# A change to a kernel

A Trainium2 kernel in raw Bass. Each change is traced through the code before it is run; then its result is given, and at the end why.

## The inputs

From the reference program:

~~~python
D_MODEL = 1024
BATCH = 1
SEQ = 512
DEPTH = 2
GLA_HEADS = 4
GLA_DK = 64
GLA_DV = 128
GLA_GATE_RANK = 16
GLA_GATE_TEMP = 16.0
GLA_CHUNK = 64
NSA_HEADS = 8
NSA_KV_GROUPS = 2
NSA_HPG = NSA_HEADS // NSA_KV_GROUPS
NSA_DH = 64
NSA_CMP_BLOCK = 32
NSA_CMP_STRIDE = 16
NSA_CMP_HIDDEN = 128
NSA_SEL_BLOCK = 64
NSA_TOPN = 16
NSA_WINDOW = 512
NSA_QBLOCK = 128
NSA_BRANCHES = 3
SGU_WIDTH = 2 * D_MODEL
SGU_GROUPS = 8
SGU_CHUNK = 128
FFN_HIDDEN = 4 * D_MODEL
NORM_EPS = 1e-6
NEG_BIG = -1e30
POS_BIG = 1e30
EVEN_PROJ_SIZES = (GLA_HEADS * GLA_DK, GLA_HEADS * GLA_DK, GLA_HEADS * GLA_DV, GLA_GATE_RANK, GLA_HEADS * GLA_DV, NSA_HEADS * NSA_DH, NSA_KV_GROUPS * NSA_DH, NSA_KV_GROUPS * NSA_DH, NSA_KV_GROUPS * NSA_DH, NSA_KV_GROUPS * NSA_DH, NSA_KV_GROUPS * NSA_DH, NSA_KV_GROUPS * NSA_DH, NSA_HEADS * NSA_BRANCHES)
EVEN_PROJ_WIDTH = sum(EVEN_PROJ_SIZES)
EVEN_MIX_WIDTH = GLA_HEADS * GLA_DV + NSA_HEADS * NSA_DH
DEPTH_2 = 1
HEAD_DIM = 64
N_HEADS_B = 4
def setup_inputs(seed=0):
    out = dict(first_inputs(seed))
    for name, value in second_inputs(seed + 1).items():
        if name != "x":
            out[name + "_2"] = value
    return out
def setup_inputs(seed=0):
    import zlib
    import numpy as np
    out = dict(_drawn_inputs(seed))
    spreads = {}
    factors = {'nsa_gate_b': 4.701,
     'o_ln_g': 3.8,
     'o_ln_b': 8.0,
     'b_ada_2': 6.216,
     'norm_mix_2': 8.0,
     'norm_ffn_2': 8.0,
     'norm_final_2': 2.781}
    for name, (base, spread) in spreads.items():
        noise = np.random.default_rng([zlib.crc32(name.encode()), seed]).standard_normal(out[name].shape)
        drawn = base * np.exp(spread * noise) if base else spread * noise
        out[name] = jnp.asarray(drawn.astype(out[name].dtype))
    for name, factor in factors.items():
        out[name] = (out[name] * factor).astype(out[name].dtype)
    return out
~~~

## The kernel

This version passes the check below. Parts that the changes do not touch are left out, as marked.

~~~python
from contextlib import ExitStack
import numpy as np
import concourse.bass as bass
from concourse import mybir
F32 = mybir.dt.float32
F32R = mybir.dt.float32r
I32 = mybir.dt.int32
ALU = mybir.AluOpType
ACT = mybir.ActivationFunctionType
AX = mybir.AxisListType
P = 128
SEQ, D = 512, 1024
NT = SEQ // P
# ... lines 14 to 17 left out
HD = 64
GQ, GK, GV, GLR, GR, NQ, KC = 0, 256, 512, 1024, 1040, 1552, 2064
KS, VS, KW, VW, NG = 2320, 2448, 2576, 2704, 2832
GLA_HEADS, CH = 4, 64
# ... lines 22 to 33 left out
        self.engine, self.semaphore, self.n = engine, semaphore, 0
# ... lines 35 to 64 left out
def program(nc, A, out):
    S, N_TILES, N_UNITS = plan()
# ... lines 67 to 81 left out
    with ctx:
# ... lines 83 to 127 left out
        W_, M_, R_, E_, X_, Y_ = 0, 4, 20, 24, 34, 66
# ... lines 129 to 138 left out
        e_t = place("e_t", [P, 8, SEQ], Y_)
# ... lines 140 to 142 left out
        o_gla = place("o_gla", [P, 4, SEQ], Y_ + 36)
        g_v = place("g_v", [P, NT, 512], Y_ + 44)
        v_sw = place("v_sw", [P, NT, 4, HD], Y_ + 52)
# ... lines 146 to 154 left out
        v_cmp = place("v_cmp", [P, NT, 2, HD], W_)
# ... lines 156 to 159 left out
        am = place("am", [P, 2, 2, P], E_ + 8)
        cum = place("cum", [P, 2, SEQ], M_)
        t1 = place("t1", [P, 2, SEQ], M_ + 4)
        state = place("state", [P, 2, 8, P], M_ + 8)
        gn_square = place("gn_square", [P, 4, SEQ], M_ + 8)
# ... lines 165 to 168 left out
        cmp_w2 = place("cmp_w2", [P, 2, HD], R_ + 1.5)
# ... lines 170 to 215 left out
        ps = ctx.enter_context(nc.psum_tensor("ps", [P, 8, 512], F32))
# ... lines 217 to 238 left out
        gla_a, gla_am, gla_ket, gla_ds, gla_s, gla_o, gla_oe = (sem(x) for x in (
            "gla_a", "gla_am", "gla_ket", "gla_ds", "gla_s", "gla_o", "gla_oe"))
        gn_sq, gn_mm, gn_ms, gn_rs, gn_spread, gn_done = (sem(x) for x in (
            "gn_sq", "gn_mm", "gn_ms", "gn_rs", "gn_spread", "gn_done"))
# ... lines 243 to 257 left out
        h_ready, gate_used, y_value, y_hi_ready, cmp_loaded, cmp_x_ready, cmp_step = (sem(x) for x in (
            "h_ready", "gate_used", "y_value", "y_hi_ready", "cmp_loaded", "cmp_x_ready", "cmp_step"))
# ... lines 260 to 298 left out
        def e_unit(x):
            return {1: (1, 0), 2: (0, 1)}.get(x, divmod(x, 2))
# ... lines 301 to 354 left out
        def _(sp):
# ... lines 356 to 447 left out
            ends = [(t, slice(0, D)) for t in range(3)] + [(3, slice(0, D // 2)), (3, slice(D // 2, D))]
# ... lines 449 to 453 left out
        def _(pool):
# ... lines 455 to 475 left out
            chain.link(nc.gpsimd.affine_select(out=gla_mask[:, CH:P], in_=gla_mask[:, CH:P], compare_op=ALU.is_ge,
                                               fill=0.0, base=-CH, pattern=[[0, CH]], channel_multiplier=1))
            nc.gpsimd.memset(am[:, :, :, :], 0.0)
# ... lines 479 to 488 left out
            nc.gpsimd.memset(keep[:, 0:SEQ:CH], 0.0).then_inc(e_masks, 1)
            pool.wait_ge(cmp_mm, 1)
            nc.gpsimd.memset(v_cmp[:, :, :, :], 0.0).then_inc(e_masks, 1)
            for hd in range(GLA_HEADS):
                pool.wait_ge(bank_free, 4 + DENSE_E + hd + 1)
                pool.wait_ge(gn_done, hd + 1)
                nc.gpsimd.tensor_tensor(o_gla[:, hd, :], o_gla[:, hd, :], e_t[:, 4 + hd, :], ALU.mult).then_inc(gla_value, 1)
# ... lines 496 to 541 left out
        def _(act):
            chain = Chain(act, act_chain)
            def split_hi(n, slot, arrived, used):
# ... lines 545 to 547 left out
                nc.scalar.activation(w_hi[:, slot, :], w_raw[:, slot, :], ACT.Copy).then_inc(w_hi_ready, 1)
# ... lines 549 to 572 left out
            def square_m(t, e, src, dst):
                c = e % 16
                return nc.scalar.activation(dst, src, ACT.Square, scale=1.0 / 32.0, accum_out=ss[:, c:c + 1])
# ... lines 576 to 583 left out
            def first_hi():
                for k in range(DK):
                    act.wait_ge(xt_done, k + 1)
                    nc.scalar.activation(x_hi[:, k, :], ps[:, k, :], ACT.Copy, scale=col_gain[:, 0, k:k + 1]).then_inc(x_hi_ready, 1)
            def turned_hi(p, a):
                for k in range(DK):
# ... lines 590 to 596 left out
                    elif p >= 4:
                        value = work[:, k // 2 % 2, 0:256]
                        chain.link(nc.scalar.activation(value, src, ACT.Identity, scale=gain, bias=col_bias[:, p - 4, k:k + 1]))
                        nc.scalar.activation(dst, value, ACT.Copy).then_inc(x_hi_ready, 1)
                    else:
                        nc.scalar.activation(dst, src, ACT.Copy, scale=gain).then_inc(x_hi_ready, 1)
# ... lines 603 to 606 left out
            def post(pass_no, e, partial, h_before, p):
# ... lines 608 to 620 left out
                def head_split_hi(i):
                    act.wait_ge(w_loaded[(n + i) % 2], loaded(n + i))
                    nc.scalar.activation(head_hi[p, i][:, :], w_raw[:, (n + i) % 2, :], ACT.Copy).then_inc(w_hi_ready, 1)
# ... lines 624 to 641 left out
            def copy_sum(pass_no):
                for t in range(NT):
                    act.wait_ge(mm_done, sum_done(pass_no, t))
                    nc.scalar.activation(m[:, t, :], bank_pair(t), ACT.Copy).then_inc(acc_free, 1)
# ... lines 646 to 661 left out
            nc.scalar.activation(small[:, 0:1], h[:, 0, 0:1], ACT.Copy).then_inc(bank_free, 4)
# ... lines 663 to 669 left out
            cload(w_gate[HD:HD + RANK, :], A["gla_w_gate"][0], e_loaded)
# ... lines 671 to 674 left out
            def take_in(x):
# ... lines 676 to 679 left out
                if name == "small" and f == 0:
                    o = nc.scalar.activation(f_row[HD:P, :], src[HD:P, :], ACT.Copy)
                elif name == "small":
                    turned_gates = src[:, 0:NT * 32].rearrange("p (t c) -> p t c", t=NT)
                    o = nc.scalar.activation(branch_gate[:, :, :], turned_gates[:, :, 32 - NG_COLS:32], ACT.Copy)
                elif name == "gq":
                    o = nc.scalar.activation(e_t[:, f, :], src, ACT.Copy, scale=HD ** -0.5)
                elif name == "gk":
                    o = nc.scalar.activation(e_t[:, 2 + f, :], src, ACT.Copy)
                elif name in ("gv0", "gv1"):
                    c = 256 * (name == "gv1")
                    o = nc.scalar.activation(g_v[:, 2 * f:2 * f + 2, c:c + 256], src.rearrange("p (t c) -> p t c", t=2), ACT.Copy)
                elif name == "kc":
                    for g in range(2):
                        lo = ps[g * HD:(g + 1) * HD, bank_, :]
                        nc.scalar.activation(x_c[0:HD, 2 * f + g, :], lo, ACT.Copy)
                        o = nc.scalar.activation(x_c[HD:P, 2 * f + g, 0:SEQ - 1], lo[:, 1:SEQ], ACT.Copy)
                elif name in ("nq0", "nq1"):
                    for z in range(2):
                        r = slice(z * HD, (z + 1) * HD)
                        nc.scalar.activation(nq_s[r, 4 * (name == "nq1") + 2 * f + z, :], ps[r, bank_, :], ACT.Copy,
                                             scale=HD ** -0.5).then_inc(heads_hi, 1)
                    return
                elif name == "ks_kw":
                    if f == 0:
                        act.wait_ge(gla_mm, 2)
                    for g in range(2):
                        r, other = slice(g * HD, (g + 1) * HD), slice((1 - g) * HD, (2 - g) * HD)
                        nc.scalar.activation(key_hi[f][g][r, :], ps[r, bank_, :], ACT.Copy).then_inc(heads_hi, 1)
                        nc.scalar.activation(key_hi[f][g][other, :], ps[r, bank_, :], ACT.Copy).then_inc(heads_hi, 1)
                    return
                else:
                    if f == 0:
                        act.wait_ge(bank_free, 4 + 18)
                    o = nc.scalar.activation(v_sw[:, 2 * f:2 * f + 2, :, :], src.rearrange("p (t x d) -> p t x d", t=2, x=4),
                                             ACT.Copy)
                o.then_inc(bank_free, 1)
            def gate_logs():
                for b_ in range(2):
                    act.wait_ge(gla_mm, b_ + 1)
                    chain.link(nc.scalar.activation(cum[:, b_, :], ps[:, 6 + b_, :], ACT.Identity, bias=b_gate[:, b_:b_ + 1]))
                    chain.link(nc.scalar.activation(t1[:, b_, :], cum[:, b_, :], ACT.Abs))
                    chain.link(nc.scalar.activation(t1[:, b_, :], t1[:, b_, :], ACT.Exp, scale=-1.0))
                for b_ in range(2):
                    nc.scalar.activation(t1[:, b_, :], t1[:, b_, :], ACT.Ln, bias=1.0).then_inc(gla_pre, 1)
            def decays():
                for b_ in range(2):
                    act.wait_ge(gla_log, b_ + 1)
                    nc.scalar.activation(chunk_decay[:, b_, :], cum[:, b_, CH - 1:SEQ:CH], ACT.Exp)
                    chain.link(nc.scalar.activation(t1[:, b_, :], cum[:, b_, :], ACT.Exp))
                    nc.scalar.activation(cum[:, b_, :], cum[:, b_, :], ACT.Exp, scale=-1.0)
                    nc.scalar.activation(k_end[:, b_, :], k_end[:, b_, :], ACT.Exp).then_inc(gla_exp, 1)
            def keep_k_end(v):
                act.wait_ge(gla_am, v + 1)
                nc.scalar.activation(k_end_t[:, v % 2, :], ps[:, 3, P:2 * P], ACT.Copy).then_inc(gla_ket, 1)
            def keep_o(v):
                b_, t = divmod(v, 4)
                act.wait_ge(gla_o, v + 1)
                if v == 0:
                    act.wait_ge(cmp_x_ready, 2)
                if v == 4:
                    act.wait_ge(cmp_x_ready, 4)
                nc.scalar.activation(o_gla[:, 2 * b_:2 * b_ + 2, t * P:(t + 1) * P],
                                     ps[:, 3:5, 3 * P:4 * P], ACT.Copy).then_inc(gla_oe, 1)
            def cmp_exp(w):
                act.wait_ge(cmp_less, w + 1)
                part = cmp_p[:, 4 * w:4 * w + 4, :, :]
                nc.scalar.activation(part, part, ACT.Exp).then_inc(cmp_exped, 1)
            def cmp_keep(w):
                act.wait_ge(cmp_turned, w + 1)
                nc.scalar.activation(cmp_pt[:, 4 * w:4 * w + 4, :], ps[:, 7, :].rearrange("p (h q) -> p h q", h=4),
                                     ACT.Copy).then_inc(cmp_kept, 1)
            def cmp_copy(w):
# ... lines 753 to 763 stand in the diff
            def in_between(x):
                if x == 1:
                    gate_logs()
                if x == 4:
                    decays()
                if x == 5:
                    act.wait_ge(gates_added, 1)
                    nc.scalar.activation(branch_gate[:, :, :], branch_gate[:, :, :], ACT.Sigmoid).then_inc(gates_added, 1)
                    act.wait_ge(e_masks, 1)
                if 7 <= x < 15:
                    keep_k_end(x - 7)
                if x == 12:
                    act.wait_ge(cmp_mm, 1)
                    nc.scalar.activation(cmp_hid[:, :, 0:CMP_N], ps[:, 7, 0:4 * CMP_N].rearrange("p (c n) -> p c n", c=4),
                                         ACT.Gelu_apprx_tanh).then_inc(cmp_act, 1)
                if x == 13:
                    act.wait_ge(e_masks, 2)
                    act.wait_ge(cmp_mm, 2)
                    nc.scalar.activation(k_cmp[:, :, :], ps[:, 7, 128:192].rearrange("p (g c) -> p g c", g=2), ACT.Copy)
                    for t in range(NT):
                        r = slice(32 * t, 32 * t + 32)
                        o = nc.scalar.activation(v_cmp[r, t, :, :], ps[r, 7, 192:320].rearrange("p (g c) -> p g c", g=2), ACT.Copy)
                    o.then_inc(cmp_act, 1)
                if x == 14:
                    cmp_copy(0)
# ... lines 789 to 798 stand in the diff
                if x == 18:
                    cmp_keep(1)
            st = S["e_in"]
            for x in range(DENSE_E):
                if x == 1:
                    split_hi(2, 0, loaded(2), 1)
                elif x % 2 == 0 and x > 2:
                    n = x // 2 + 1
                    split_hi(n, n % 2, loaded(n), x)
                ahead_of(x)
                take_in(x)
                in_between(x)
            def n_stat(u):
                return att_stat[:, u % 2, :]
            def n_exp(u, z):
                it, t, half = N_UNITS_E[u]
                nk = P * (t + 1)
                act.wait_ge(n_maxed, 2 * u + z + 1)
                if u >= 2:
                    act.wait_ge(n_turned, 2 * (u - 2) + z + 1)
                nc.scalar.activation(n_prob[:, u % 2, z, 0:nk], ps[:, 2 * (u % 2) + z, 0:nk], ACT.Exp, scale=-1.0,
                                     bias=n_stat(u)[:, z:z + 1], accum_out=n_stat(u)[:, 2 + z:3 + z]).then_inc(n_exped, 1)
            def n_copy(u, z):
                it, t, half = N_UNITS_E[u]
                nk = P * (t + 1)
                act.wait_ge(n_turned, 2 * u + z + 1)
                if u >= 3:
                    act.wait_ge(n_valued, 2 * ((u - 3) // 2) + z + 1)
                nc.scalar.activation(n_prob_t[u % 3][:, z, 0:nk], ps[:, 4 + 2 * z, 0:nk], ACT.Copy).then_inc(n_copied, 1)
            def take_r(x):
                act.wait_ge(mm_done, x + 1)
                nc.scalar.activation(e_t[:, 4 + x - DENSE_E, :], ps[:, 7, :], ACT.Tanh, scale=0.5).then_inc(r_tanh, 1)
            def gla_high(hd):
                act.wait_ge(gla_value, hd + 1)
                nc.scalar.activation(gla_hi[:, hd, :], o_gla[:, hd, :], ACT.Copy).then_inc(gla_hi_ready, 1)
            def split_hi_part(n, part):
                if part == 0:
                    act.wait_ge(w_loaded[n % 2], loaded(n))
                    act.wait_ge(mm_done, 2 * (n - 1))
                c = slice(part * TILE // 2, (part + 1) * TILE // 2)
                o = nc.scalar.activation(w_hi[:, n % 2, c], w_raw[:, n % 2, c], ACT.Copy)
# ... lines 840 to 858 left out
            for hd in range(GLA_HEADS):
# ... lines 860 to 900 left out
            def y_high(f):
                act.wait_ge(y_value, f + 1)
                nc.scalar.activation(y_hi[:, f, :], work[:, f % 2, :], ACT.Copy).then_inc(y_hi_ready, 1)
# ... lines 904 to 908 left out
            for i in range(st.count):
# ... lines 910 to 915 left out
                if i == 2:
                    for half in range(2):
                        act.wait_ge(ws_mm, half + 1)
                        nc.scalar.activation(w_st[:, 4 * half:4 * half + 4, :].rearrange("p g t -> p (g t)"),
                                             ps[:, 4 + half, :], ACT.Copy).then_inc(ws_copied, 1)
                if i == 4:
                    for half in range(2):
                        act.wait_ge(ws_mm, half + 3)
                        nc.scalar.activation(w_sum[:, 4 * half:4 * half + 4, :].rearrange("p g t -> p (g t)"),
                                             ps[:, 6 + half, :], ACT.Copy).then_inc(ws_copied, 1)
# ... lines 926 to 939 left out
            for i in range(6):
                if i > 1:
                    split_next(st, i, 0, i // 2)
                for f in range(2):
# ... lines 944 to 952 left out
                    nc.scalar.activation(dst, src, ACT.Copy, scale=HD ** -0.5 if u < 6 else 1.0).then_inc(bank_free, 1)
            def copy_v(name, i, q, it, first_col):
                st = S[name]
                split_next(st, i, q, it)
                for f in range(2):
                    act.wait_ge(mm_done, st.done + 2 * i + f + 1)
                    nc.scalar.activation(v_ab[:, 2 * f:2 * f + 2, first_col:first_col + 256],
                                         ps[:, (st.unit + 2 * i + f) % 4, :].rearrange("p (t c) -> p t c", t=2),
                                         ACT.Copy).then_inc(bank_free, 1)
            copy_v("s_va", 0, 0, 0, 0)
            def keep_far(x):
# ... lines 964 to 967 left out
                nc.scalar.activation(s_prob[:, x % 2, :].rearrange("p (r j) -> p r j", r=4),
                                     ps[:, (st.unit + 2 + x) % 4, :].rearrange("p (j r) -> p r j", r=4),
                                     ACT.Copy).then_inc(bank_free, 1)
            def take_far(x):
                act.wait_ge(far_turned, x + 1)
                nc.scalar.activation(v_ab[:, :, 256 + P * x:256 + P * (x + 1)],
                                     ps[:, 4 + x, :].rearrange("p (r c) -> p r c", r=4), ACT.Copy).then_inc(far_ready, 1)
# ... lines 975 to 992 left out
            def copy_turned(u):
# ... lines 994 to 999 left out
                nc.scalar.activation(s_prob_t[:, s, 0:n], ps[:, 2 + s, 0:n], ACT.Copy).then_inc(a_copied, 1)
            def take_filled(j):
# ... lines 1002 to 1011 left out
                elif name == "s_qkb":
                    nc.scalar.activation(q_kb[:, 2 * i + f, :], src, ACT.Copy,
                                         scale=HD ** -0.5 if i == 0 else 1.0).then_inc(bank_free, 1)
                elif kind == "straight":
                    nc.scalar.activation(v_ab[:, 2 * f:2 * f + 2, 768:1024], src.rearrange("p (t c) -> p t c", t=2),
                                         ACT.Copy).then_inc(bank_free, 1)
# ... lines 1018 to 1055 left out
            for f in range(DK):
                act.wait_ge(y_value, 16 + f + 1)
                nc.scalar.activation(mg_hi[:, f, :], gate_of(f), ACT.Copy).then_inc(y_hi_ready, 1)
# ... lines 1059 to 1089 left out
            first, second = slice(0, D // 2), slice(D // 2, D)
# ... lines 1091 to 1097 left out
        def _(dve):
# ... lines 1099 to 1210 left out
            def gate_sums():
                dve.wait_ge(e_masks, 1)
                for b_ in range(2):
                    dve.wait_ge(gla_pre, b_ + 1)
                    chain.link(nc.vector.tensor_scalar(cum[:, b_, :], cum[:, b_, :], 0.0, None, ALU.min))
                    chain.link(nc.vector.tensor_tensor(cum[:, b_, :], cum[:, b_, :], t1[:, b_, :], ALU.subtract))
                    chain.link(nc.vector.tensor_scalar(cum[:, b_, :], cum[:, b_, :], 1.0 / 16.0, None, ALU.mult))
                    chain.link(nc.vector.tensor_tensor_scan(cum[:, b_, :], keep[:, :], cum[:, b_, :], 0.0,
                                                            ALU.mult, ALU.add))
                    c3 = cum[:, b_, :].rearrange("p (n c) -> p n c", c=CH)
                    nc.vector.tensor_tensor(k_end[:, b_, :].rearrange("p (n c) -> p n c", c=CH),
                                            c3[:, :, CH - 1:CH].broadcast_to([P, 8, CH]), c3,
                                            ALU.subtract).then_inc(gla_log, 1)
            def decayed():
                dve.wait_ge(bank_free, 4 + 6)
                for b_ in range(2):
                    dve.wait_ge(gla_exp, b_ + 1)
                    nc.vector.tensor_tensor(e_t[:, b_, :], e_t[:, b_, :], t1[:, b_, :], ALU.mult)
                    chain.link(nc.vector.tensor_tensor(k_end[:, b_, :], k_end[:, b_, :], e_t[:, 2 + b_, :], ALU.mult))
                    nc.vector.tensor_tensor(e_t[:, 2 + b_, :], e_t[:, 2 + b_, :], cum[:, b_, :], ALU.mult).then_inc(gla_ops, 1)
            def cmp_blocks(step):
                x, part = divmod(step, 2)
                if step >= 2:
                    dve.wait_ge(cmp_step, step - 1)
                for g in range(2):
                    src = x_c[:, 2 * x + g, :].rearrange("p (c s) -> p s c", s=CMP_STRIDE)
                    o = nc.vector.tensor_tensor(
                        cmp_x[:, step % 2, :, g, :], src[:, 0:CMP_STRIDE:2, part:part + CMP_N],
                        cmp_pos[:, x, 8 * part:8 * part + 8].unsqueeze(2).broadcast_to([P, 8, CMP_N]), ALU.add)
                o.then_inc(cmp_x_ready, 1)
            def keep_causal(v):
                dve.wait_ge(gla_a, v + 1)
                if v >= 2:
                    dve.wait_ge(gla_o, v - 1)
                for j in range(2):
                    o = nc.vector.copy_predicated(am[:, v % 2, j, :], gla_mask[:, :].bitcast(I32),
                                                  ps[:, 3 + j, 0:P])
                o.then_inc(gla_am, 1)
            def next_states(v):
                b_, t = divmod(v, 4)
                dve.wait_ge(gla_ds, v + 1)
                for c in range(2 if t < 3 else 1):
                    n = 2 * t + c
                    chain.link(nc.vector.scalar_tensor_tensor(
                        state[:, b_, n + 1, :], state[:, b_, n, :], chunk_decay[:, b_, n:n + 1],
                        ps[:, 5 + c, 0:P], ALU.mult, ALU.add))
                dve.sem_inc(gla_s, 1)
            def cmp_max(w):
                stat = small[:, 32 + 16 * w:48 + 16 * w]
                part = cmp_p[:, 4 * w:4 * w + 4, :, :]
                dve.wait_ge(cmp_scored, w + 1)
                add = nc.vector.tensor_tensor(
                    part, ps[:, 7, :].rearrange("p (t h c) -> p h t c", h=4, t=NT),
                    cmp_add[:, :, :].unsqueeze(1).broadcast_to([P, 4, NT, 32]), ALU.add)
                chain.link(add)
                flat = part.rearrange("p h t c -> p (h t) c")
                chain.link(nc.vector.tensor_reduce(stat, flat, AX.X, ALU.max))
                nc.vector.tensor_tensor(flat, flat, stat.unsqueeze(2).broadcast_to([P, 16, 32]),
                                        ALU.subtract).then_inc(cmp_less, 1)
            def cmp_scale(w):
                stat = small[:, 32 + 16 * w:48 + 16 * w]
                part = cmp_p[:, 4 * w:4 * w + 4, :, :]
                flat = part.rearrange("p h t c -> p (h t) c")
                dve.wait_ge(cmp_exped, w + 1)
                chain.link(nc.vector.tensor_tensor(part, part, cmp_one[:, :, :].unsqueeze(1).broadcast_to([P, 4, NT, 32]),
                                                   ALU.mult))
                chain.link(nc.vector.tensor_reduce(stat, flat, AX.X, ALU.add))
                chain.link(nc.vector.tensor_scalar(stat, stat, 1e-30, None, ALU.max))
                chain.link(nc.vector.reciprocal(stat, stat))
                dve.wait_ge(gates_added, 2)
                chain.link(nc.vector.tensor_tensor(
                    stat.rearrange("p (h t) -> p h t", h=4), stat.rearrange("p (h t) -> p h t", h=4),
                    branch_gate[:, :, 12 * w:12 * w + 12:3].rearrange("p t h -> p h t"), ALU.mult))
                nc.vector.tensor_tensor(flat, flat, stat.unsqueeze(2).broadcast_to([P, 16, 32]),
                                        ALU.mult).then_inc(cmp_ready, 1)
            def gn_scale(hd):
                dve.wait_ge(gn_spread, hd + 1)
                nc.vector.scalar_tensor_tensor(o_gla[:, hd, :], o_gla[:, hd, :], gla_norm[:, hd:hd + 1], ps[:, 3 + hd, :],
                                               ALU.mult, ALU.mult).then_inc(gn_done, 1)
            def in_between(x):
                if x == 2:
                    gate_sums()
                if x == 3:
                    dve.wait_ge(e_loaded, 16 * 3)
                    dve.wait_ge(bank_free, 4 + 3)
                    nc.vector.tensor_tensor(branch_gate[:, :, :], branch_gate[:, :, :],
                                            gate_rows[:, :].unsqueeze(1).broadcast_to([P, NT, NG_COLS]),
                                            ALU.add).then_inc(gates_added, 1)
                if x == 5:
                    nc.vector.memset(state[:, :, 0, :], 0.0)
# ... lines 1301 to 1325 left out
                if x == 19:
                    for hd in range(GLA_HEADS):
                        gn_scale(hd)
            def heads_low(x):
                bank_ = x % 3
                for z in range(2):
                    r, other = slice(z * HD, (z + 1) * HD), slice((1 - z) * HD, (2 - z) * HD)
                    hd = 2 * (x - 12) + z
                    dve.wait_ge(heads_hi, hd + 1)
                    o = nc.vector.scalar_tensor_tensor(nq_s[other, hd, :], ps[r, bank_, :], HD ** -0.5,
                                                       nq_s[r, hd, :].bitcast(F32), ALU.mult, ALU.subtract)
                o.then_inc(bank_free, 1)
            def keys_low(x):
                bank_, f = x % 3, x - 16
                for g in range(2):
                    r, other = slice(g * HD, (g + 1) * HD), slice((1 - g) * HD, (2 - g) * HD)
# ... lines 1342 to 1376 left out
            def n_take(pair):
                it, t, half = N_UNITS_E[2 * pair]
                toks = slice(t * P, (t + 1) * P)
                src, hi, lo = ps[:, 5, 0:P], nsa_hi[:, it, toks], nsa_lo[:, it, toks]
# ... lines 1381 to 1383 left out
            def gate_r(x):
# ... lines 1385 to 1388 left out
                nc.vector.scalar_tensor_tensor(e_t[:, 4 + hd, :], e_t[:, 4 + hd, :], 1.0, ps[:, 7, :],
                                               ALU.add, ALU.mult).then_inc(bank_free, 1)
            def gla_part(hd):
                dve.wait_ge(gla_hi_ready, hd + 1)
                nc.vector.tensor_tensor(gla_lo[:, hd, :], o_gla[:, hd, :], gla_hi[:, hd, :].bitcast(F32),
                                        ALU.subtract).then_inc(gla_ready, 1)
            def split_lo_part(n, part):
                dve.wait_ge(w_hi_ready, n + 1)
                c = slice(part * TILE // 2, (part + 1) * TILE // 2)
# ... lines 1398 to 1421 left out
            for hd in range(GLA_HEADS):
# ... lines 1423 to 1429 left out
            def mlp_up(l, part):
# ... lines 1431 to 1433 left out
                for i in range(st.count):
# ... lines 1435 to 1438 left out
                    for f in range(2):
                        taken(st, i, f)
                        blk = slice(i * 2 + f, i * 2 + f + 1)
# ... lines 1442 to 1580 left out
            def norm_rows(u):
# ... lines 1582 to 1586 left out
                nc.vector.tensor_scalar(o_rows[:, pair % 2, half * HD:(half + 1) * HD], ps[:, 4 + half, 0:HD],
# ... lines 1588 to 1594 left out
            def take_pair(pair):
                dil_, it, t, half = S_UNITS[2 * pair]
                blk, toks = (it if dil_ else 2 + it), slice(t * P, (t + 1) * P)
                src, hi, lo = ps[:, 5, P:2 * P] if dil_ else ps[:, 4, 0:P], yt_hi[:, blk, toks], yt_lo[:, blk, toks]
# ... lines 1599 to 1621 left out
            def split_half(n, part):
                if part == 0:
                    dve.wait_ge(w_hi_ready, n + 1)
                c = slice(part * TILE // 2, (part + 1) * TILE // 2)
# ... lines 1626 to 1742 left out
            whole, halves = slice(0, D), (slice(0, D // 2), slice(D // 2, D))
# ... lines 1744 to 1757 left out
        def _(pe):
# ... lines 1759 to 1776 left out
            def head_tile(p, st, i, a, first, between=None):
                n, toks, base = st.first + i, slice(256 * a, 256 * a + 256), x_base(p, a)
                hi, lo = head_by8(head_hi, p, i), head_by8(head_lo, p, i)
                pe.wait_ge(w_hi_ready, n + 1)
                if first:
# ... lines 1782 to 1785 left out
                    for k, f in ([(k, f) for f in range(2) for k in range(begun)] +
                                 [(k, f) for k in range(begun, DK) for f in range(2)]):
                        pe.wait_ge(x_ready, base + max(k + 1, begun + f if begun else 1))
                        o = mm3(ps[:, (st.unit + 2 * i + f) % 4, toks], hi[:, k, f * P:(f + 1) * P],
                                lo[:, k, f * P:(f + 1) * P], x_hi[:, k, toks], x_lo[:, k, toks],
# ... lines 1791 to 1794 left out
                for f in range(2):
                    dst, blk = ps[:, (st.unit + 2 * i + f) % 4, toks], slice(f * P, (f + 1) * P)
                    if a == 0:
                        pe.wait_ge(bank_free, st.unit + 2 * i + f + 1)
                    for k in range(DK):
                        nc.tensor.matmul(dst, hi[:, k, blk], x_hi[:, k, toks], start=(k == 0), stop=False)
                        nc.tensor.matmul(dst, hi[:, k, blk], x_lo[:, k, toks], start=False, stop=False)
# ... lines 1802 to 1804 left out
                for f in range(2):
                    dst, blk = ps[:, (st.unit + 2 * i + f) % 4, toks], slice(f * P, (f + 1) * P)
                    for k in range(DK):
                        o = nc.tensor.matmul(dst, lo[:, k, blk], x_hi[:, k, toks], start=False, stop=(k == DK - 1))
                    if a:
                        o.then_inc(mm_done, 1)
            def turned_tile(st, i, source=None, q=None, after=None):
# ... lines 1812 to 1814 left out
                for f in range(2):
                    b_ = (st.unit + 2 * (i if q is None else q) + f) % 4
                    pe.wait_ge(bank_free, i * 2 + (st.unit + f + 1))
                    blk = slice(f * P, (f + 1) * P)
# ... lines 1819 to 1833 left out
            def straight_tile(st, i, q):
# ... lines 1835 to 1837 left out
                for t in range(NT):
# ... lines 1839 to 1841 left out
                    for k in range(DK):
                        toks = slice(t * P, (t + 1) * P)
                        o = mm3(ps[:, b_, (t % 2) * 256:(t % 2) * 256 + 256], x_hi[:, k, toks], x_lo[:, k, toks],
# ... lines 1845 to 1881 left out
            def summed(name, pass_no, a_hi, a_lo, ready=None, base=0, by_token=False, before=None, order=(2, 3, 0, 1)):
                st = S[name]
                def part(i, t):
# ... lines 1885 to 1888 left out
                    s, toks = (st.first + i) % 2, slice(t * P, (t + 1) * P)
                    hi, lo = by2(w_hi, s), by2(w_lo, s)
                    for half in range(2):
                        for kk in range(2):
                            k, cols = i * 2 + kk, slice(half * 512, half * 512 + 512)
                            lo_part = a_lo[:, t, k * P:(k + 1) * P] if by_token else a_lo[:, k, toks]
                            o = mm3(ps[:, 2 * t + half, :], a_hi[:, k, toks], lo_part, hi[:, kk, cols], lo[:, kk, cols],
# ... lines 1896 to 1923 left out
            def dense(x, middle):
# ... lines 1925 to 1937 left out
                elif name in ("gv0", "gv1", "vs_vw"):
                    for t in (2 * f, 2 * f + 1):
                        for k in range(DK):
                            toks = slice(t * P, (t + 1) * P)
                            o = mm3(ps[:, bank_, (t % 2) * 256:(t % 2) * 256 + 256], x_hi[:, k, toks], x_lo[:, k, toks],
# ... lines 1943 to 1945 left out
                else:
                    blk = slice(f * P, (f + 1) * P) if name != "small" else slice(P, 2 * P)
# ... lines 1948 to 1962 left out
            def gate_scores():
                pe.wait_ge(e_loaded, 16 * 3)
                pe.wait_ge(bank_free, 4 + 1)
                for b_ in range(2):
                    nc.tensor.matmul(ps[:, 6 + b_, :], w_gate[HD:HD + RANK, b_ * P:(b_ + 1) * P], f_row[HD:HD + RANK, :],
                                     start=True, stop=True).then_inc(gla_mm, 1)
            def cmp_hidden(step):
                x, part = divmod(step, 2)
# ... lines 1971 to 1976 left out
                                         cmp_x[:, step % 2, a, :, :].rearrange("p g c -> p (g c)"),
                                         start=(part == 0 and a == 0), stop=(part == 1 and a == 7))
                o.then_inc(cmp_step if step < 3 else cmp_mm, 1)
            def cmp_keys():
                pe.wait_ge(cmp_act, 1)
                for g in range(2):
                    for half in range(2):
                        nc.tensor.matmul(ps[half * HD:(half + 1) * HD, 7, 128 + 32 * g:160 + 32 * g], cmp_w2[:, 0, :],
                                         cmp_hid[:, g, :], start=True, stop=True)
                for t in range(NT):
                    for g in range(2):
                        o = nc.tensor.matmul(ps[32 * t:32 * t + 32, 7, 192 + HD * g:192 + HD * (g + 1)], cmp_hid[:, 2 + g, :],
                                             cmp_w2[:, 1, :], start=True, stop=True)
                o.then_inc(cmp_mm, 1)
            def cmp_products(w):
                pe.wait_ge(cmp_act, 2)
                pe.wait_ge(bank_free, 4 + 14 + 2 * w)
                if w:
                    pe.wait_ge(cmp_less, w)
                for j in range(4):
                    o = nc.tensor.matmul(ps[32 * j:32 * j + 32, 7, :], k_cmp[:, w, :], nq_s[:, 4 * w + j, :].bitcast(F32),
                                         start=True, stop=True)
                o.then_inc(cmp_multiplied, 1)
            def cmp_scores(w):
                pe.wait_ge(cmp_copied, w + 1)
                for t in range(NT):
                    o = nc.tensor.transpose(ps[:, 7, t * P:(t + 1) * P], gn_sum[:, t * P:(t + 1) * P], ident[:, :])
                o.then_inc(cmp_scored, 1)
            def cmp_turn(w):
                pe.wait_ge(cmp_ready, w + 1)
                pe.wait_ge(cmp_less, 2)
                if w:
                    pe.wait_ge(cmp_kept, w)
                for j in range(4):
                    o = nc.tensor.transpose(ps[:, 7, j * P:(j + 1) * P],
                                            cmp_p[:, 4 * w + j, :, :].rearrange("p t c -> p (t c)"), ident[:, :])
                o.then_inc(cmp_turned, 1)
            def scores_gla(v):
                b_, t = divmod(v, 4)
                toks = slice(t * P, (t + 1) * P)
# ... lines 2017 to 2027 stand in the diff
                if v == 0:
                    pe.wait_ge(bank_free, 4 + 8)
                if v == 4:
                    pe.wait_ge(bank_free, 4 + 12)
                pe.wait_ge(gla_ket, v + 1)
                if v:
                    pe.wait_ge(gla_s, v)
                for c in range(2):
                    r = slice(c * CH, (c + 1) * CH)
                    for j in range(2):
                        hd = 2 * b_ + j
                        o = nc.tensor.matmul(ps[j * HD:(j + 1) * HD, 5 + c, 0:P],
                                             k_end_t[r, v % 2, j * HD:(j + 1) * HD], g_v[r, t, hd * P:(hd + 1) * P],
                                             start=True, stop=True)
                o.then_inc(gla_ds, 1)
            def o_gla_of(v):
                b_, t = divmod(v, 4)
                pe.wait_ge(gla_am, v + 1)
                pe.wait_ge(gla_s, v + 1)
# ... lines 2047 to 2061 stand in the diff
                pe.wait_ge(gla_ket, 8)
                for hd in range(GLA_HEADS):
                    o = nc.tensor.matmul(ps[32 * hd:32 * hd + 32, 4, :], ones[:, 0:32], gn_square[:, hd, :], start=True, stop=True)
                o.then_inc(gn_mm, 1)
            def gn_spreads():
                pe.wait_ge(gn_rs, 1)
                for hd in range(GLA_HEADS):
                    r = slice(32 * hd, 32 * hd + 32)
# ... lines 2070 to 2083 stand in the diff
                dense(x, in_the_middle)
                if x == 1:
                    gate_scores()
                if 8 <= x < 16:
# ... lines 2088 to 2093 stand in the diff
                    cmp_keys()
                if x == 14:
                    cmp_products(0)
                if x == 16:
                    cmp_scores(1)
                if x in (17, 18):
                    cmp_turn(x - 17)
            def n_scores(u):
                it, t, half = N_UNITS_E[u]
                hd, g, nk, toks = 2 * it + half, it // 2, P * (t + 1), slice(t * P, (t + 1) * P)
                if u >= 2:
                    pe.wait_ge(n_exped, 2 * u - 2)
                elif u:
                    pe.wait_ge(gn_done, 1)
                else:
                    pe.wait_ge(bank_free, 4 + 18)
                for z in range(2):
                    dst = ps[:, 2 * (u % 2) + z, 0:nk]
                    nc.tensor.matmul(dst, nq_s[:, hd, toks], key_hi[z][g][:, 0:nk], start=True, stop=False)
                    nc.tensor.matmul(dst, nq_s[:, hd, toks], key_lo[z][g][:, 0:nk],
                                     start=False, stop=True).then_inc(n_scored, 1)
            def n_turn(u, z):
                it, t, half = N_UNITS_E[u]
                pe.wait_ge(n_scaled, 2 * u + z + 1)
                if u:
                    pe.wait_ge(n_copied, 2 * (u - 1) + z + 1)
                else:
                    pe.wait_ge(gn_done, 2 + 2 * z)
                for i in range(t + 1):
                    o = nc.tensor.transpose(ps[:, 4 + 2 * z, i * P:(i + 1) * P], n_prob[:, u % 2, z, i * P:(i + 1) * P], ident[:, :])
                o.then_inc(n_turned, 1)
            def n_values(pair, z):
                it, t, half = N_UNITS_E[2 * pair]
                g = it // 2
                pe.wait_ge(n_copied, 2 * (2 * pair + 1) + z + 1)
                if z == 0 and pair:
                    pe.wait_ge(n_taken, pair)
                for i in range(t + 1):
                    for half in range(2):
                        o = nc.tensor.matmul(ps[half * HD:(half + 1) * HD, 5, 0:P], v_sw[:, i, 2 * z + g, :],
                                             n_prob_t[(2 * pair + half) % 3][:, z, i * P:(i + 1) * P],
                                             start=(z == 0 and i == 0), stop=False)
                for half in range(2 * z):
                    o = nc.tensor.matmul(ps[half * HD:(half + 1) * HD, 5, 0:P], v_cmp[:, t, g, :], cmp_pt[:, 2 * it + half, :],
                                         start=False, stop=True)
                o.then_inc(n_valued, 1)
            def fill_r(x, k):
                i, f = divmod(x, 2)
# ... lines 2142 to 2145 left out
                hi, lo, blk = by8(w_hi, i % 2), by8(w_lo, i % 2), slice(f * P, (f + 1) * P)
# ... lines 2147 to 2155 left out
            def e_part(i, t):
                st = S["e_out"]
                pe.wait_ge(w_lo_ready, st.first + i + 1)
                s, toks = (st.first + i) % 2, slice(t * P, (t + 1) * P)
                hi, lo = by2(w_hi, s), by2(w_lo, s)
                src_hi, src_lo = (gla_hi, gla_lo) if E_OUT[i] < 2 else (nsa_hi, nsa_lo)
                for half in range(2):
                    for kk in range(2):
                        k, cols_ = (2 * E_OUT[i] + kk) % 4, slice(half * 512, half * 512 + 512)
                        o = mm3(ps[:, 2 * t + half, :], src_hi[:, k, toks], src_lo[:, k, toks], hi[:, kk, cols_], lo[:, kk, cols_],
# ... lines 2166 to 2263 left out
            def far_unit(x):
                st, (i, f) = S["s_va"], divmod(x + 2, 2)
# ... lines 2266 to 2269 left out
                hi, lo, blk = by8(w_hi, s), by8(w_lo, s), slice(f * P, (f + 1) * P)
# ... lines 2271 to 2286 left out
            def s_scores(u):
                s = u % 2
                dil_, it, t, half = S_UNITS[u]
                r, toks = slice(half * HD, (half + 1) * HD), slice(t * P, (t + 1) * P)
# ... lines 2291 to 2294 left out
                if not dil_:
                    n, hd = P * (t + 1), 2 * it + half
                    nc.tensor.matmul(ps[:, s, 0:n], q_kb[r, it, toks], q_kb[r, 2 + it, 0:n], start=True, stop=False)
# ... lines 2298 to 2301 left out
                nc.tensor.matmul(ps[:, s, 256 - n0:256], q_k[r, it, toks],
# ... lines 2303 to 2324 left out
            def s_values(u):
                s, pair = u % 2, u // 2
                dil_, it, t, half = S_UNITS[u]
                v = it * P + half * HD
# ... lines 2329 to 2334 left out
                for i in range(n0):
                    nc.tensor.matmul(ps[:, 4 + half, 0:HD], s_prob_t[:, s, i * P:(i + 1) * P],
                                     v_ab[:, t + 1 - n0 + i, v:v + HD], start=(i == 0), stop=False)
                for g in (1, 2):
                    for c in range(4):
                        lhs = s_prob_t[:, s, (n0 + g - 1) * P + 32 * c:(n0 + g - 1) * P + 32 * c + 32]
                        o = nc.tensor.matmul(ps[32 * c:32 * c + 32, 4 + half, 0:HD], lhs,
                                             v_ab[:, c, 256 * g + v:256 * g + v + HD], start=False, stop=(g == 2))
                o.then_inc(a_valued, 1)
            def pair_values(pair):
# ... lines 2345 to 2347 left out
                for i in range(t + 1):
                    for half in range(2):
                        v = 768 + it * P + half * HD
                        o = nc.tensor.matmul(ps[half * HD:(half + 1) * HD, 4, 0:P], v_ab[:, i, v:v + HD],
# ... lines 2352 to 2358 left out
            def fill(j, k):
# ... lines 2360 to 2369 left out
                if kind == "up":
                    if f == 0 and k == 0:
                        pe.wait_ge(a_taken, N_S // 4)
                    hi, lo, cols = by2(w_hi, s), by2(w_lo, s), slice(f * P, (f + 1) * P)
                    o = mm3(ps[:, bank_, :], hi[:, k, cols], lo[:, k, cols], yt_hi[:, k, :], yt_lo[:, k, :], k == 0, k == 1)
                elif kind == "straight":
                    for part in range(2):
                        t, kk = 2 * f + k // 4, 2 * (k % 4) + part
                        toks = slice(t * P, (t + 1) * P)
                        o = mm3(ps[:, bank_, (k // 4) * 256:(k // 4) * 256 + 256], x_hi[:, kk, toks], x_lo[:, kk, toks],
                                hi[:, kk, :], lo[:, kk, :], kk == 0, kk == DK - 1)
                else:
                    blk = slice(f * P, (f + 1) * P)
# ... lines 2383 to 2395 left out
            def pair_scores(pair):
                dil_, it, t, _ = S_UNITS[2 * pair]
                heads, toks = [(half, slice(half * HD, (half + 1) * HD)) for half in range(2)], slice(t * P, (t + 1) * P)
# ... lines 2399 to 2401 left out
                if not dil_:
                    n = P * (t + 1)
                    for s, r in heads:
                        nc.tensor.matmul(ps[:, s, 0:n], q_kb[r, it, toks], q_kb[r, 2 + it, 0:n], start=True, stop=False)
# ... lines 2406 to 2410 left out
                for s, r in heads:
                    nc.tensor.matmul(ps[:, s, 256 - n0:256], q_k[r, it, toks],
# ... lines 2413 to 2440 left out
            for name, first in (("s_upb", 2),):
# ... lines 2442 to 2445 left out
                for f in range(DK):
                    if f >= 4:
                        pe.wait_ge(bank_free, st.unit + f + 1)
                    cols = slice(f * P, (f + 1) * P)
# ... lines 2450 to 2478 left out
~~~

## The check

Each version is built for the chip and then run in the instruction-level simulator with its race detector on. The run must end, and the outputs must be finite and agree with the reference within bounds. A version can fail by a data race, a semaphore race, a deadlock, NaN or inf, wrong values, a read of memory that it has not written, or a refusal by the build. The simulator fills memory that was never written with NaN and refuses most reads of bytes that still belong to an earlier tile. The race detector takes semaphore waits and drains, with what follows from them, as order. Queue order serves between TensorE's matmuls and transposes, except in the row-tile case below; on another engine it does not order a compute instruction's write after an earlier compute instruction's read, whatever the distance. It also counts as data races, when nothing orders them, two engines on one PSUM bank and 32-partition quadrant, reads included; two matmuls from different row tiles of one tiling mode into one bank and quadrant; and two Pool instructions in which different Q7 cores both read or both write the same 16 partitions, the cores being counted from each operand's start partition. A wait on an engine's compute instruction covers its earlier compute instructions. Most reads of SBUF or PSUM bytes last written under another tensor's name are refused, padding included.

## Change 1, to the kernel above

~~~diff
--- before.py
+++ after.py
@@ -753,11 +753,16 @@
                 act.wait_ge(cmp_multiplied, w + 1)
                 nc.scalar.activation(gn_sum[:, :], ps[:, 7, :], ACT.Copy).then_inc(cmp_copied, 1)
             def ahead_of(x):
-                if 9 <= x < 17:
-                    keep_o(x - 9)
+                if 10 <= x < 18:
+                    keep_o(x - 10)
                 if x == 16:
                     cmp_copy(1)
                 if x == 17:
+                    act.wait_ge(gla_oe, 8)
+                    for hd in range(GLA_HEADS):
+                        o = nc.scalar.activation(gn_square[:, hd, :], o_gla[:, hd, :], ACT.Square)
+                    o.then_inc(gn_sq, 1)
+                if x == 18:
                     act.wait_ge(gn_mm, 1)
                     nc.scalar.activation(gn_sum[:, :], ps[:, 4, :], ACT.Sqrt, scale=4.0 / P,
                                          bias=small[:, 21:22]).then_inc(gn_ms, 1)
@@ -789,10 +794,6 @@
                 if x == 15:
                     cmp_exp(0)
                 if x == 16:
-                    act.wait_ge(gla_oe, 8)
-                    for hd in range(GLA_HEADS):
-                        o = nc.scalar.activation(gn_square[:, hd, :], o_gla[:, hd, :], ACT.Square)
-                    o.then_inc(gn_sq, 1)
                     cmp_exp(1)
                 if x == 17:
                     cmp_keep(0)
@@ -2017,11 +2018,12 @@
                 pe.wait_ge(gla_ops, 2)
                 if v:
                     pe.wait_ge(gla_ket, v)
-                if v >= 2:
-                    pe.wait_ge(gla_oe, v - 1)
                 for j in range(2):
                     r = slice(j * HD, (j + 1) * HD)
                     nc.tensor.matmul(ps[:, 3 + j, 0:P], e_t[r, 2 + b_, toks], e_t[r, b_, toks], start=True, stop=True)
+            def turn_gla(v):
+                b_, t = divmod(v, 4)
+                toks = slice(t * P, (t + 1) * P)
                 nc.tensor.transpose(ps[:, 3, P:2 * P], k_end[:, b_, toks], ident[:, :]).then_inc(gla_a, 1)
             def ds_gla(v):
                 b_, t = divmod(v, 4)
@@ -2047,15 +2049,15 @@
                 pe.wait_ge(gla_ket, min(v + 2, 8))
                 if v:
                     pe.wait_ge(gla_oe, v)
-                for j in range(2):
-                    hd = 2 * b_ + j
-                    nc.tensor.matmul(ps[:, 3 + j, 3 * P:4 * P], g_v[:, t, hd * P:(hd + 1) * P], am[:, v % 2, j, :],
-                                     start=True, stop=False)
                 for c in range(2):
                     for j in range(2):
                         r = slice(j * HD, (j + 1) * HD)
-                        o = nc.tensor.matmul(ps[:, 3 + j, 3 * P + c * CH:3 * P + (c + 1) * CH], state[r, b_, 2 * t + c, :],
-                                             e_t[r, b_, t * P + c * CH:t * P + (c + 1) * CH], start=False, stop=(c == 1))
+                        nc.tensor.matmul(ps[:, 3 + j, 3 * P + c * CH:3 * P + (c + 1) * CH], state[r, b_, 2 * t + c, :],
+                                         e_t[r, b_, t * P + c * CH:t * P + (c + 1) * CH], start=(c == 0), stop=False)
+                for j in range(2):
+                    hd = 2 * b_ + j
+                    o = nc.tensor.matmul(ps[:, 3 + j, 3 * P:4 * P], g_v[:, t, hd * P:(hd + 1) * P], am[:, v % 2, j, :],
+                                         start=False, stop=True)
                 o.then_inc(gla_o, 1)
             def gn_sums():
                 pe.wait_ge(gn_sq, 1)
@@ -2070,14 +2072,10 @@
                     nc.tensor.matmul(ps[:, 3 + hd, :], ident[r, 32 * hd:32 * hd + 1].broadcast_to([32, P]), gn_sum[r, :],
                                      start=True, stop=True).then_inc(gn_spread, 1)
             def in_the_middle(x):
-                if 9 <= x < 17:
-                    o_gla_of(x - 9)
                 if x == 15:
                     cmp_scores(0)
                 if x == 16:
                     cmp_products(1)
-                if x == 17:
-                    gn_sums()
                 if x == 19:
                     gn_spreads()
             for x in range(DENSE_E):
@@ -2088,6 +2086,12 @@
                     ds_gla(x - 8)
                 if 7 <= x < 15:
                     scores_gla(x - 7)
+                if 9 <= x < 17:
+                    o_gla_of(x - 9)
+                if 7 <= x < 15:
+                    turn_gla(x - 7)
+                if x == 17:
+                    gn_sums()
                 if 9 <= x < 13:
                     cmp_hidden(x - 9)
                 if x == 13:
~~~

### Trace

1. Hunks in order.
- ACT `ahead_of`: `keep_o` moves from `keep_o(x - 9)` at 9 <= x < 17 to `keep_o(x - 10)` at 10 <= x < 18. It reads banks 3 and 4, columns 384 to 511, writes `o_gla`, and increments `gla_oe`. The four squares (`gn_square`, `gn_sq`) come in at x == 17, and the square root (`gn_mm`, bank 4, `gn_sum`, `gn_ms`) goes to x == 18.
- ACT `in_between`: the squares leave x == 16.
- PE `scores_gla`: `pe.wait_ge(gla_oe, v - 1)` goes. The transpose to bank 3, columns 128 to 255, with its `gla_a` increment, becomes `turn_gla`.
- PE `o_gla_of`: the state products come first with `start=(c == 0)`, and the `g_v` product comes last with `stop=True` and the `gla_o` increment.
- PE `in_the_middle`: loses `o_gla_of` and `gn_sums`.
- PE loop: after `dense(x)` and `ds_gla(x - 8)`, the order is `scores_gla(x - 7)`, `o_gla_of(x - 9)`, `turn_gla(x - 7)`, and `gn_sums` at 17.

2. Accumulation in `o_gla_of`. Does the c = 1 product, issued without start, add onto stale data? For j = 0, the c = 0 product starts in bank 3, columns 384 to 447, with 128 output partitions. By the Trainium skill's PSUM page, a starting matmul clears the written-bits of the whole 2 KiB bank over the quadrants it writes. The c = 1 product at columns 448 to 511 therefore finds clear bits and overwrites. The `g_v` product then covers 384 to 511 with bits set and adds to both. Bank 4 behaves alike for j = 1. The scores and the transpose in these banks are single-shot, so no open sum is lost. The values are right.

3. Row tiles. `state[r, ...]` and `e_t[r, ...]` use rows 0 to 63 for j = 0 and 64 to 127 for j = 1. Their outputs go to bank 3 and bank 4 respectively, both in the scores and in the state products. No two different 64-row tiles meet in one bank; `g_v` and the transpose contract over all 128 rows. This closes.

4. `turn_gla(v)` against `keep_o(v - 2)`. The transpose follows `o_gla_of(v - 2)` directly on PE and writes bank 3, which `keep_o(v - 2)` reads. Can they overlap? With the new placement ACT runs `keep_o(v - 2)` in `ahead_of(v + 8)`, after `keep_k_end(v)` in `in_between(v + 7)`. That one has `act.wait_ge(gla_am, v + 1)`, and `keep_causal(v)` first has `dve.wait_ge(gla_a, v + 1)`, which the transpose itself increments. So the transpose is complete before the ACT read. For v = 2, `keep_o(0)` at x = 10 follows `keep_k_end(2)` at x = 9. The shift by one iteration is what orders this pair.

5. `scores_gla(v)` against earlier readers of banks 3 and 4. Its waits are now `pe.wait_ge(gla_ops, 2)` and `pe.wait_ge(gla_ket, v)`. The readers are these:
- `keep_causal(v - 1)` is behind `gla_am`, hence behind `keep_k_end(v - 1)` and `gla_ket` = v: covered.
- `keep_k_end(v - 1)` is itself the v-th `gla_ket` increment: covered.
- `keep_o(v - 3)` reads what `o_gla_of(v - 3)` wrote at PE iteration v + 6, and its place on ACT must be found.

6. Is `keep_o(v - 3)` before or after `keep_k_end(v - 1)` on ACT? The loop body is `ahead_of(x)`, `take_in(x)`, `in_between(x)`. `keep_k_end(v - 1)` stands in `in_between(v + 6)`. `keep_o(v - 3)` now stands in `ahead_of(v + 7)`, which is later. So `gla_ket` = v says nothing about it. Under the old `keep_o(x - 9)` it stood in `ahead_of(v + 6)`, before that `keep_k_end`, and the removed `gla_oe` wait covered the reads as well.

7. First collision, v = 3. PE at x = 9 issues `scores_gla(2)`, `o_gla_of(0)`, `turn_gla(2)`. ACT at x = 9 ends with `keep_k_end(2)`, making `gla_ket` 3. ACT at x = 10 starts `keep_o(0)`: after `gla_o` >= 1 it reads `ps[:, 3:5, 3 * P:4 * P]`. PE at x = 10 issues `dense(10, ...)`, `ds_gla(2)`, `scores_gla(3)`. The last needs `gla_ket` >= 3, already met before `keep_o(0)` begins, and writes `ps[:, 3 + j, 0:P]` in banks 3 and 4 over all quadrants. The columns differ, yet the bank and quadrants are the same.

8. Could another PE wait order it?
- `ds_gla(2)` waits `gla_ket` 3 and `gla_s` 2. `gla_s` comes from DVE's `next_states`, behind `gla_ds`; neither of those rests on `keep_o(0)`.
- `o_gla_of(1)`, with `pe.wait_ge(gla_oe, v)` for v = 1, would cover `keep_o(0)`, but it stands after `scores_gla(3)` in the new loop.
- `cmp_hidden(0)` at x = 9 belongs to the compression inputs, which DVE writes.
- The waits of `dense(10)` are partly left out. Its bank is 10 % 3, last used by unit 7, whose `take_in(7)` precedes `keep_o(0)`. The weight split that ACT issues at x = 10 is tile 6, ahead of `keep_o(0)`, and PE unit 10 uses tile 5. An ACT signal after `keep_o(0)` in that iteration is `take_in(10)`, which itself needs unit 10's matmuls.
No printed wait closes the pair.

9. Middle and last trips. For v = 5, `scores_gla(5)` at PE x = 12 meets `keep_o(2)` at ACT x = 12. For v = 7, `scores_gla(7)` at x = 14 meets `keep_o(4)` at ACT x = 14. So v = 3 to 7 all have an unordered PE write and ACT read of one bank. The dense matmuls between probably give ACT time to finish, but elapsed time is not an order for the detector. The Trainium skill's PSUM page says that two engines on one bank and quadrant collide even at disjoint columns, and that the guard must go by bank and quadrant.

10. `am` reuse. `keep_causal(v)` waits `gla_o` >= v - 1, that is `o_gla_of(v - 2)`, which now precedes `turn_gla(v)` on PE. Its source scores precede the `gla_a` increment too. No cycle: `o_gla_of(v - 2)` needs `gla_ket` v, given at ACT x = v + 6, and `gla_oe` v - 2, given at the start of ACT x = v + 7 from a product issued one PE iteration earlier.

11. Group norm tail. `keep_o(7)` at ACT x = 17 waits `gla_o` 8, issued by PE at x = 16. The squares then wait `gla_oe` 8. `gn_square` lies over `state`, whose last readers end before `gla_o` = 8. PE's `gn_sums` after `dense(17)` waits `gn_sq` 1 and writes bank 4 with all `keep_o` reads done. ACT's square root at x = 18 waits `gn_mm` 1; `cmp_scores(1)`, the earlier reader of `gn_sum`, was issued at PE x = 16, before `gn_sums`. `gn_spreads` inside unit 19 follows `gn_rs`. No hang and no further conflict appears here.

12. Weighing. The sums, the written-bits, the transpose and the tail hold. One fault stands: removing the `gla_oe` wait from `scores_gla` while moving `keep_o` behind the `gla_ket` that was left to guard it. From v = 3 on, PE writes banks 3 and 4 with nothing ordering it after ACT's read. The forecast is a data race by PSUM bank conflict, between `scores_gla(3)` and `keep_o(0)`; only an unseen wait inside `dense` could alter that.

Verdict before the run: it fails with a data race (chance of passing: 7 in 100).

### Result

The version failed with a data race.

~~~text
PsumBankConflict: PSUM bank conflict (core 0): PE WRITE(ps) and the earlier Activation READ(ps) both use PSUM bank 3, partitions 0-31, and nothing orders them: the earlier instruction is Activation instruction #69 and engine PE is only synchronized with Activation instructions through #67.
Prior Instruction I-1348 : ACT Activation wait:S[cmp_x_ready]>=2 out=[dt.float32@o_gla_set:[[2048, 128], [512, 2], [1, 128]]] in=[dt.float32@ps_set+1920:[[4096, 128], [512, 2], [1, 128]], 0, 1, 0] func=ActivationFunctionType.Copy  update:S[gla_oe]++1
Current Instruction I-6601 :  PE Matmult wait:S[gla_ket]>=3 out=[dt.float32@ps_set+1536:[[4096, 128], [1, 128]]] in=[dt.float32@e_t_set+384:[[4096, 64], [1, 128]], dt.float32@e_t_set+1408:[[4096, 64], [1, 128]]] start_tensor_calc=True stop_tensor_calc=True tile_size=(64, 128) tile_position=(0, 0) 
~~~

## Trying a fix

Steps 5 to 7 found it: I-6601 is `scores_gla(3)`, waiting only `gla_ket` >= 3 and writing bank 3 at +1536; I-1348, Activation #69, is `keep_o(0)` reading at +1920. A repair by a `gla_oe` wait in `scores_gla` must wait `gla_oe` >= v - 2; the old v - 1 would deadlock, its product now coming later.

~~~diff
--- before.py
+++ after.py
@@ -2019,4 +2019,6 @@
                 if v:
                     pe.wait_ge(gla_ket, v)
+                if v >= 3:
+                    pe.wait_ge(gla_oe, v - 2)
                 for j in range(2):
                     r = slice(j * HD, (j + 1) * HD)
~~~

For v = 3 to 7 the wait puts `keep_o(v - 3)` before the score writes to both banks. Its product was issued one PE iteration earlier, so no cycle appears; `cmp_x_ready` 4 for `keep_o(4)` needs compression steps issued well before. `turn_gla` and the copies stay ordered through `gla_am`. The remaining risk lies in left-out DVE lines around the later square root, and in a fault hidden by the first; both look small. Chance of passing: 86 in 100.

The patched version passed the check.

The passing run confirms that `pe.wait_ge(gla_oe, v - 2)` clears the reported conflict and that none hid behind it; it was not run on a chip. The patch cures the fault. It gives up the overlap of `keep_o(v - 3)` with the score writes and restores part of a wait that the change had removed. The message shows only the `gla_ket` wait on I-6601; `scores_gla(3)` also has `pe.wait_ge(gla_ops, 2)` before it, which does not cover the read.

## Why change 1 failed

The deciding rule, in the message and the PSUM page of the Trainium skill alike, goes by bank and quadrant even at disjoint columns. Before the change, `pe.wait_ge(gla_oe, v - 1)` covered the copy, which also stood ahead of the counted `gla_ket` increment on ACT. If the two accesses overlap on a chip, that page gives `PSUM_COLLISION` and mostly wrong read data; not run.

The trace in hindsight. Step 6 decided it, and step 7 named the exact pair; step 9's pairs at 12 and 14 hold. The failing run settles the doubt of steps 8 and 12 about unseen waits in `dense`: none of them covered the read. Step 9's remark that ACT would probably finish in time is a guess and bore no weight. The patched version's pass agrees with steps 4 and 11, which found the transpose and the group norm tail ordered.

To carry over. When a consumer's copy is moved later on its engine or a wait on its semaphore is dropped, check for each next write by another engine to that PSUM bank and quadrant, whatever its columns, whether some remaining wait, directly or through other engines, counts an increment that is ordered after the copy.
